# A change to a kernel

A Trainium2 kernel in Tile. Each change is traced through the code before it is run; then its result is given, and at the end why.

## The inputs

From the reference program:

~~~python
D_MODEL = 2048
BATCH = 1
SEQ = 512
DEPTH = 1
CHUNK = 64
PLE_DIM = 256
EPS = 1e-6
ATT_HEAD_DIM = 64
ATT_WIDTH = D_MODEL // 2
ATT_HEADS = ATT_WIDTH // ATT_HEAD_DIM
BAND_CHUNKS = 9
MAX_REL_DIST = 256
GLA_HEADS = 4
GLA_WIDTH = D_MODEL // 2
GLA_DV = GLA_WIDTH // GLA_HEADS
GLA_KEY_WIDTH = GLA_WIDTH // 2
GLA_DK = GLA_KEY_WIDTH // GLA_HEADS
GLA_GATE_RANK = 16
GLA_GATE_TAU = 16.0
MIX_WIDTH = ATT_WIDTH + GLA_WIDTH
IN_SPLITS = (ATT_WIDTH, ATT_WIDTH, ATT_WIDTH,
             GLA_KEY_WIDTH, GLA_KEY_WIDTH,
             GLA_WIDTH, GLA_WIDTH,
             GLA_GATE_RANK)
IN_PROJ_WIDTH = sum(IN_SPLITS)
D_FF = 5632
CONV_WIDTH = 3
kernel_name = "hybrid_chunked_attn_gla_convffn_ple"
_drawn_inputs = setup_inputs
def setup_inputs(seed: int = 0) -> dict:
    key = jax.random.key(seed)
    ks = jax.random.split(key, 20)
    f32 = jnp.float32
    def nrm(k, shape, scale):
        return jax.random.normal(k, shape, f32) * scale
    def gain(k, shape):
        return 1.0 + 0.05 * jax.random.normal(k, shape, f32)
    return {
        "x": nrm(ks[0], (BATCH, SEQ, D_MODEL), 1.0),
        "p": nrm(ks[1], (DEPTH, BATCH, SEQ, PLE_DIM), 1.0),
        "norm_mix_w": gain(ks[2], (DEPTH, D_MODEL)),
        "w_in": nrm(ks[3], (DEPTH, D_MODEL, IN_PROJ_WIDTH), D_MODEL ** -0.5),
        "att_rel_bias": nrm(ks[4], (DEPTH, ATT_HEADS, 2 * MAX_REL_DIST + 1), 0.3),
        "w_gla_gate_up": nrm(ks[5], (DEPTH, GLA_GATE_RANK, GLA_KEY_WIDTH), GLA_GATE_RANK ** -0.5),
        "b_gla_gate": nrm(ks[6], (DEPTH, GLA_KEY_WIDTH), 0.5),
        "gla_norm_w": gain(ks[7], (DEPTH, GLA_DV)),
        "w_out": nrm(ks[8], (DEPTH, MIX_WIDTH, D_MODEL), MIX_WIDTH ** -0.5),
        "norm_ffn_w": gain(ks[9], (DEPTH, D_MODEL)),
        "w_ffn_up": nrm(ks[10], (DEPTH, D_MODEL, 2 * D_FF), D_MODEL ** -0.5),
        "w_ffn_conv": nrm(ks[11], (DEPTH, CONV_WIDTH, 2 * D_FF), CONV_WIDTH ** -0.5),
        "b_ffn_conv": nrm(ks[12], (DEPTH, 2 * D_FF), 0.02),
        "w_ffn_down": nrm(ks[13], (DEPTH, D_FF, D_MODEL), D_FF ** -0.5),
        "norm_ple_w": gain(ks[14], (DEPTH, D_MODEL)),
        "w_ple_gate": nrm(ks[15], (DEPTH, D_MODEL, D_MODEL), D_MODEL ** -0.5),
        "w_ple_proj": nrm(ks[16], (DEPTH, PLE_DIM, D_MODEL), PLE_DIM ** -0.5),
        "final_norm_w": gain(ks[17], (D_MODEL,)),
    }
def setup_inputs(seed=0):
    import zlib
    import numpy as np
    out = dict(_drawn_inputs(seed))
    spreads = {}
    factors = {'gla_norm_w': 2.707, 'b_ffn_conv': 4.21, 'norm_ple_w': 21.289, 'att_rel_bias': 3.219}
    for name, (base, spread) in spreads.items():
        noise = np.random.default_rng([zlib.crc32(name.encode()), seed]).standard_normal(out[name].shape)
        drawn = base * np.exp(spread * noise) if base else spread * noise
        out[name] = __import__('jax').numpy.asarray(drawn.astype(out[name].dtype))
    for name, factor in factors.items():
        out[name] = (out[name] * factor).astype(out[name].dtype)
    return out
~~~

## The kernel

This version passes the check below. Parts that the changes do not touch are left out, as marked.

~~~python
from contextlib import ExitStack
import concourse.bass as bass
import concourse.tile as tile
from concourse import mybir
from concourse.masks import make_identity
from concourse._compat import with_exitstack
F32 = mybir.dt.float32
F32R = mybir.dt.float32r
I32 = mybir.dt.int32
AF = mybir.ActivationFunctionType
ALU = mybir.AluOpType
P = 128
T = 512
D = 2048
KD = D // P
CHUNK = 64
NCH = T // CHUNK
TT = T // P
EPS = 1e-6
DFF = 5632
FB = DFF // P
CHUNKS = (16, 14, 14)
TAU = 16.0
NEG = -1.0e30
OPS = ("R11", "R21", "R22", "N1", "T3", "N2", "T4")
PRODUCTS = {"P1": ("L11", "R11", "A"), "P2": ("L12", "R21", "B"), "P6": ("S2", "N2", "A"), "P5": ("S1", "N1", "C"),
            "P7": ("S3", "T3", "A"), "P3": ("S4", "R22", "C"), "P4": ("L22", "T4", "A"),
            "PP": ("L11", None, None)}
PLAIN = ("P1", "P2", "P6", "P5", "P7", "P3", "P4")
HALVES = ("P1", "P2", "P6", "P7", "P4", "P5", "P3")
RINGS = {"wr": ("r0", "r1", "r2"), "wh": ("h0", "h1", "h2"), "wl": ("l0", "l1", "l2")}
FRONT_RINGS = {"u": ("u0", "u1"), "c": ("c0",), "x": ("r6",)}
BACK_RINGS = {"u": ("u2", "u3", "u0", "u1"), "c": ("c1", "c2", "c0"), "x": ("x0", "x1")}
PAIR_TAGS = ("r3", "r4", "r5", "r6", "r7", "u0", "u1", "c0")
LATE = ("c1", "x0", "x1", "u2", "u3", "c2", "r8")
@with_exitstack
def encoder_block(ctx: ExitStack, tc: tile.TileContext, A, out):
    nc = tc.nc
    PSUM = bass.MemoryType.PSUM
    cp = ctx.enter_context(tc.tile_pool(name="const", bufs=1))
    tp = ctx.enter_context(tc.tile_pool(name="tmp", bufs=1))
    pg = ctx.enter_context(tc.tile_pool(name="pages", bufs=1))
    dp = ctx.enter_context(tc.tile_pool(name="dram", bufs=1, space=bass.MemoryType.DRAM))
    hctx = ExitStack()
    hp = hctx.enter_context(tc.tile_pool(name="h", bufs=1))
    pctx = ExitStack()
    pm = pctx.enter_context(tc.tile_pool(name="pm", bufs=4, space=PSUM))
    pa = pctx.enter_context(tc.tile_pool(name="pa", bufs=4, space=PSUM))
    class InOrder:
        def __init__(self, engine):
            self.engine, self.on = engine, False
        def __getattr__(self, name):
            f = getattr(self.engine, name)
            def call(*args, **kw):
                ins = f(*args, **kw)
                if self.on:
                    tc.keep_in_program_order(ins)
                return ins
            return call
    vec, act, ten = InOrder(nc.vector), InOrder(nc.scalar), InOrder(nc.tensor)
    ident = cp.tile([P, P], F32, name="ident")
    make_identity(nc, ident)
    ones = cp.tile([P, P], F32, name="ones")
    nc.gpsimd.memset(ones, 1.0)
    epst = cp.tile([P, 1], F32, name="epst")
    nc.gpsimd.memset(epst, EPS)
    warm = cp.tile([P, 1], F32, name="warm")
    nc.scalar.activation(warm, ones[:, 0:1], AF.Copy)
    pw = pa.tile([P, T], F32, tag="aux", name="pw")
    for _ in range(11):
        nc.tensor.matmul(pw[:, :P], ones, ones, start=True, stop=True)
    acc = cp.tile([P, T], F32, name="acc")
    rb = cp.tile([P, T], F32, name="rb")
    rtok = cp.tile([P, TT], F32, name="rtok")
    cw = cp.tile([P, 2 * FB, 4], F32, name="cw")
    counts = {}
    rings = dict(RINGS)
    def use_rings(new):
        rings.update(new)
        for ring in new:
            counts[ring] = 0
    def page(ring, name, dt=F32, shape=(P, 1024)):
        tags = rings[ring]
        i = counts.get(ring, 0)
        counts[ring] = i + 1
        tag = tags[i % len(tags)]
        return page_pool(tag).tile(list(shape), dt, tag=tag, name=name)
    late = []
    def page_pool(tag):
        return late[0] if tag in LATE else pg
    aux = [lambda name: pa.tile([P, T], F32, tag="aux", name=name)]
    def psum_mm(name):
        return pm.tile([P, T], F32, tag="mm", name=name)
    def psum_aux(name):
        return aux[0](name)
# ... lines 96 to 108 left out
    def mm3(po, whi, wlo, act, start, stop):
        nc.tensor.matmul(po, whi, act[:, 0, :], start=start, stop=False)
        nc.tensor.matmul(po, whi, act[:, 1, :], start=False, stop=False)
        nc.tensor.matmul(po, wlo, act[:, 0, :], start=False, stop=stop)
    def proj(po, srcs, acts, name, order=None):
        nk = len(acts)
        order = list(order or range(nk))
        per = 8
        tiles = {}
        for i, kt in enumerate(order):
            h = kt // per
            if h not in tiles:
                tiles[h] = srcs[h] if isinstance(srcs[h], tuple) else wtile(srcs[h], f"{name}_{h}")
            hi, lo = tiles[h]
            o = (kt % per) * P
            mm3(po, hi[:, o:o + P], lo[:, o:o + P], acts[kt], i == 0, i == nk - 1)
    def split(dst, src):
        nc.scalar.activation(dst[:, 0, :], src, AF.Copy)
        nc.vector.tensor_tensor(dst[:, 1, :], src, dst[:, 0, :].bitcast(F32), ALU.subtract)
    def split_scaled(dst, src, col):
        nc.scalar.activation(dst[:, 0, :], src, AF.Copy, scale=col)
        nc.vector.scalar_tensor_tensor(dst[:, 1, :], src, col, dst[:, 0, :].bitcast(F32), ALU.mult, ALU.subtract)
    def sq_acc(src, first, cl=slice(0, T)):
        if first:
            act.activation(acc[:, cl], src, AF.Square)
        else:
            s = tp.tile([P, T], F32, tag="sq", name="sq")[:, cl]
            act.activation(s, src, AF.Square)
            vec.tensor_tensor(acc[:, cl], acc[:, cl], s, ALU.add)
    def rstd_tok(parts, n, dst):
# ... lines 139 to 144 left out
        w = tp.tile([P, 4 * TT], F32, tag="tok", name="tok", bufs=2)
# ... lines 146 to 152 left out
    def rstd_bc(rt):
        nt = rt.shape[1]
        dg = tp.tile([P, T], F32, tag="dg", name="dg")
        for t in range(nt):
            vec.tensor_scalar(dg[:, t * P:(t + 1) * P], ident, rt[:, t:t + 1], None, ALU.mult)
        pb = psum_aux("pb")[:, :nt * P]
        ten.matmul(pb, ones, dg[:, :nt * P], start=True, stop=True)
        return pb
    def rstd_wide(sumsq, n, dst, a):
        c = sumsq.shape[1]
        ms = psum_aux("msw")[:, :c]
        ten.matmul(ms, ones, sumsq, start=True, stop=True)
        act.activation(dst, ms, AF.Ln, scale=1.0 / n, bias=epst)
        t = tp.tile([P, T], F32, tag="dg", name="nwt")[:, :c]
        vec.tensor_scalar(a, ms, 1.0 / n, EPS, ALU.mult, ALU.add)
        act.activation(dst, dst, AF.Exp, scale=-0.5)
        vec.tensor_tensor(t, dst, dst, ALU.mult)
        vec.scalar_tensor_tensor(t, t, -0.5, a, ALU.mult, ALU.mult)
        vec.scalar_tensor_tensor(dst, t, 1.5, dst, ALU.add, ALU.mult)
    def slot(i, name, dt=F32R):
        return hp.tile([P, 2, T], dt, tag=f"h{i}", name=name)
    pairs = [pg.tile([P, 2, T], F32, tag=t, name=f"pair_{t}") for t in PAIR_TAGS]
    def xslot(i, name):
        return pairs[i % 8][:, i // 8, :]
    cols = cp.tile([P, 4 * KD + 6], F32, name="cols")
    nmix, nffn, nple, nfin = (cols[:, i * KD:(i + 1) * KD] for i in range(4))
# ... lines 179 to 181 left out
    def load_input(kt):
        if kt == 0:
            nc.sync.dma_start(cols, A["cols"])
        xt = xslot(kt, f"x0_{kt}")
        nc.sync.dma_start(xt, A["x"][kt])
        h = slot(kt, f"h1_{kt}")
        split_scaled(h, xt, nmix[:, kt:kt + 1])
        h1.append(h)
        return xt
    def vproj(src, c, evict, first=False, between=None, then=None):
        ps = [psum_mm(f"v{c}_{t}") for t in range(TT)]
        for kp in range(KD // 2):
# ... lines 194 to 206 left out
            for j in range(2):
# ... lines 208 to 210 left out
                for t in range(TT):
# ... lines 212 to 214 left out
                    nc.tensor.matmul(ps[t], h1[kt][:, 1, sl], wh, start=False, stop=kt == KD - 1)
        if then is not None:
            then()
        for t in range(TT):
            nc.scalar.activation(evict(t), ps[t], AF.Copy, scale=rtok[:, t:t + 1])
    def first_stats():
        rstd_tok([acc], D, rtok)
        nc.scalar.activation(rb, rstd_bc(rtok), AF.Copy)
    xa, xb = [], []
    def scratch(name, shape):
        return dp.tile(list(shape), F32, name=name)
    def operand_scratch(name, kb):
        n = (min(4, kb), kb - 4)
        return {(op, g): dp.tile([P, n[g] * 256], F32, name=f"{name}_{op}{g}") for op in OPS for g in range(2)}
    def store_operand(xd, op, k, src):
        c = k % 4 * 256
        nc.sync.dma_start(xd[op, k // 4][:, c:c + 256], src)
    def store_pair(xd, k, a, b, t=None):
        t = (page("x", "tp") if t is None else t).rearrange("p (o t) -> p o t", o=4)
        a0, a1, b0, b1 = a[:, 0:256], a[:, 256:512], b[:, 0:256], b[:, 256:512]
        ops = dict(R11=a0, R21=b0, R22=b1, N1=t[:, 0, :], T3=t[:, 1, :], N2=t[:, 2, :], T4=t[:, 3, :])
        def store(*names):
            for op in names if xd else ():
                store_operand(xd, op, k, ops[op])
        store("R11", "R21", "R22")
        vec.tensor_tensor(ops["N1"], a0, a1, ALU.subtract)
        store("N1")
        vec.tensor_tensor(ops["T3"], b1, a1, ALU.subtract)
        store("T3")
        vec.scalar_tensor_tensor(ops["N2"], ops["N1"], -1.0, b1, ALU.mult, ALU.subtract)
        store("N2")
        vec.scalar_tensor_tensor(ops["T4"], ops["N2"], -1.0, b0, ALU.mult, ALU.subtract)
        store("T4")
        return ops
    X_TAGS = [(op, g) for op in ("R11", "R21", "N2", "N1", "T3", "R22", "T4") for g in range(2)]
    def xtile(op, g, name, dt=F32R):
        pool = xa[0] if X_TAGS.index((op, g)) < 6 else xb[0]
        return pool.tile([P, 2, 1024], dt, tag=f"{op}{g}", name=name)
    mixd = operand_scratch("mix", 8)
    ppd = scratch("ppd", (8, 2, P, T))
    nbank = [0]
    aux_tags = ["b4", "b5", "b6", "b7"]
    def aux_bank(name):
        nbank[0] += 1
        return pp_.tile([P, T], F32, tag=aux_tags[nbank[0] % len(aux_tags)], name=name)
    class Stage:
        def __init__(self, name, units, kb, xd, weights, after, sums, edge, last=PLAIN, begin=None, begin_at=0,
                     chained=False, pace=None, late=(), single=False):
            self.name, self.kb, self.xd, self.weights, self.after = name, kb, xd, weights, after
            self.begin, self.begin_at, self.pace, self.late = begin, begin_at, pace, late
            self.chained, self.tail, self.quarter = chained, [None, None], None
            self.n = (4, kb - 4 - 2 * chained)
            self.x = {}
            n = len(units)
            self.units = [Unit(self, u, last if i >= n - 2 else PLAIN, edge if i < 2 or i >= n - 2 else sums)
                          for i, u in enumerate(units)]
            for i in range(n):
                self.units[i].pos = i
            if single:
                self.groups = [[u] for u in self.units]
                return
            self.units[0].first = True
            for i in range(2):
                self.units[i].head = i
                self.units[n - 2 + i].last = i
            self.groups = [self.units[:2]] + [[u] for u in self.units[2:-2]] + [self.units[-2:]]
        def load(self, op, g):
            w = self.n[g] * 256
            t = xtile(op, g, f"{self.name}_{op}{g}")
            self.x[op, g] = t
            nc.sync.dma_start(t[:, 1, :w].bitcast(F32), self.xd[op, g][:, :w])
        def split(self, op, g, body=True, tails=(0, 1)):
            w = self.n[g] * 256
            t = self.x[op, g]
            raw = t[:, 1, :w]
            if body:
                act.activation(t[:, 0, :w], raw.bitcast(F32), AF.Copy)
                vec.tensor_tensor(raw, raw.bitcast(F32), t[:, 0, :w].bitcast(F32), ALU.subtract)
            if self.chained and g == 1:
                for i in tails:
                    c, src = slice(512 + 256 * i, 768 + 256 * i), self.tail[i][op]
                    act.activation(t[:, 0, c], src, AF.Copy)
                    vec.tensor_tensor(t[:, 1, c], src, t[:, 0, c].bitcast(F32), ALU.subtract)
    NEEDS = {"dma": ("L11", "L12", "S1", "S2*", "S3", "L22"), "dve": ("L11", "L12", "L21", "L22", "S1*", "S2*"),
             "s3": ("L11", "L12", "L21", "L22", "S1*", "S2*")}
    class Unit:
        def __init__(self, stage, u, order, sums):
            self.stage, self.u, self.order, self.sums = stage, u, order, sums
            self.first, self.head, self.last = False, None, None
            self.w, self.tag = {}, {}
            if sums == "dma":
                self.uses = dict(L11=2, L12=2, S1=2, S2=2, S3=1, L22=1)
                self.made = {"S2", "S4"}
            else:
                self.uses = dict(L11=3, L12=2, S1=2, S2=2, L21=2, L22=2)
                self.made = {"S1", "S2", "S3", "S4"}
            self.parts = dict(C11=2, C12=2, C22=2, C21=1)
            self.have = set()
            self.left = dict(A=4, B=1, C=2)
            self.o = None
            self.banks = {}
    free = [f"r{i}" for i in (3, 4, 5)]
    wanted = []
    def raw_page(unit, name):
        unit.tag[name] = free.pop(0)
        t = page_pool(unit.tag[name]).tile([P, 1024], F32, tag=unit.tag[name], name=name.lower())
        unit.w[name] = t
        return t
    def made_page(unit, name):
        wanted.remove((unit, name + "*"))
        return raw_page(unit, name)
# ... lines 326 to 344 left out
    def used(unit, name):
        unit.uses[name] -= 1
        if unit.uses[name] == 0:
            free.append(unit.tag[name])
            issue()
# ... lines 350 to 376 left out
    def prep(i, own=None):
        prep_low(prep_high(i, own))
# ... lines 379 to 381 left out
        unit, prod = steps[i]
# ... lines 383 to 398 left out
        unit.w[prod] = hi, lo
        return unit, key, hi[:, :n], lo[:, :n], raw[:, :n]
    def prep_low(p):
        if p:
            unit, key, hi, lo, raw = p
            vec.tensor_tensor(lo, raw, hi.bitcast(F32), ALU.subtract)
            used(unit, key)
    banks = [f"b{i}" for i in range(3)]
    def bank(name):
        tag = banks.pop(0)
        return tag, pp_.tile([P, T], F32, tag=tag, name=name)
    def product(unit, prod, at=None, between=None):
        if prod == "PP":
            return embedding(unit)
# ... lines 413 to 428 left out
    def collect(unit, prod):
# ... lines 430 to 433 left out
        t = t[:, 0:256]
        unit.left[b] -= 1
        if unit.left[b] == 0:
            banks.append(tag)
        if unit.o is None:
            unit.o = page("u", "u").rearrange("p (s t) -> p s t", s=2)
        quarter, sign = {"P1": ("C11", 1), "P2": ("C11", 1), "P6": ("C12", 1), "P5": ("C22", -1),
                         "P7": ("C22", -1), "P3": ("C12", 1), "P4": ("C21", -1)}[prod]
        s, h = int(quarter[1]) - 1, int(quarter[2]) - 1
        dst = unit.o[:, s, 256 * h:256 * h + 256]
# ... lines 444 to 448 left out
        unit.parts[quarter] -= 1
        if unit.last is not None and unit.stage.quarter and unit.parts[quarter] == 0:
            unit.stage.quarter(unit, quarter)
    x_in = A["x"].rearrange("(s m) p t -> m p s t", s=2)
    streams = [x_in] + [scratch(f"x{i}d", (8, P, 2, T)) for i in range(1, 4)]
    h2d, h3d = operand_scratch("h2", 8), operand_scratch("h3", 8)
    gd = [operand_scratch(f"g{i}", n // 2) for i, n in enumerate(CHUNKS)]
    x3d = scratch("x3d", (8, P, 2, T))
    def load_x(src, unit):
        unit.xs = page("c", "xs").rearrange("p (s t) -> p s t", s=2)
        nc.sync.dma_start(unit.xs, src[unit.u])
    def residual(dst, unit):
        vec.tensor_tensor(unit.xs, unit.o, unit.xs, ALU.add)
        nc.sync.dma_start(dst[unit.u], unit.xs)
    def squares(unit, at, c=slice(0, T)):
        def square(s):
            if unit.first and s == 0:
                act.activation(acc[:, c], unit.xs[:, s, c], AF.Square)
            else:
                sqt[unit, s] = tp.tile([P, T], F32, tag="sq", name="sq")[:, c]
                act.activation(sqt[unit, s], unit.xs[:, s, c], AF.Square)
        def add(s):
            if (unit, s) in sqt:
                vec.tensor_tensor(acc[:, c], acc[:, c], sqt[unit, s], ALU.add)
        return [(at + i, k, lambda f=f, s=s: f(s)) for i, k, f, s in ((0, 2, square, 0), (1, 1, add, 0), (1, 2, square, 1),
                                                                      (2, 1, add, 1))]
    sqt = {}
    def weighted(col, unit):
        m = unit.u
        for s in range(2):
            act.activation(unit.o[:, s, :], unit.xs[:, s, :], AF.Copy, scale=col[:, m + 8 * s:m + 8 * s + 1])
    def last_quarter(nxt, col):
        def quarter(unit, name):
            m, s, h = unit.u, int(name[1]) - 1, int(name[2]) - 1
            c = slice(256 * h, 256 * h + 256)
            a0, a1, b0, b1 = (unit.o[:, i // 2, 256 * (i % 2):256 * (i % 2) + 256] for i in range(4))
            if name == "C11":
                t = page("x", "tp").rearrange("p (o t) -> p o t", o=4)
                nxt().tail[unit.last] = dict(R11=a0, R21=b0, R22=b1, N1=t[:, 0, :], T3=t[:, 1, :], N2=t[:, 2, :], T4=t[:, 3, :])
            t = nxt().tail[unit.last]
            def add():
                vec.tensor_tensor(unit.xs[:, s, c], unit.o[:, s, c], unit.xs[:, s, c], ALU.add)
            def scale():
                act.activation(unit.o[:, s, c], unit.xs[:, s, c], AF.Copy, scale=col[:, m + 8 * s:m + 8 * s + 1])
            def parts():
                if name == "C12":
                    vec.tensor_tensor(t["N1"], a0, a1, ALU.subtract)
                    vec.scalar_tensor_tensor(t["N2"], t["N1"], -1.0, b1, ALU.mult, ALU.subtract)
                    vec.tensor_tensor(t["T3"], b1, a1, ALU.subtract)
                if name == "C21":
                    vec.scalar_tensor_tensor(t["T4"], t["N2"], -1.0, b0, ALU.mult, ALU.subtract)
            agenda[now[0] + 1] += [(1, add), (2, scale)]
            agenda[now[0] + 2].append((1, parts))
        return quarter
    def after_norm(dst, xd, col):
        def after(unit):
            if unit.last is not None:
                return [(1, 0, lambda: nc.sync.dma_start(dst[unit.u], unit.xs))] + squares(unit, 6 + unit.last * 2)
            return [(0, 1, lambda: residual(dst, unit)), (1, 2, lambda: weighted(col, unit)),
                    (2, 1, lambda: store_pair(xd, unit.u, unit.o[:, 0, :], unit.o[:, 1, :]))] + squares(unit, 3)
        return after
    def after_add(dst):
        return lambda unit: [({0: 2, 1: 8}.get(unit.head, 0), 1, lambda: residual(dst, unit))]
    rb2 = rb[:, None, :].broadcast_to([P, 2, T])
    held = {}
    def after_up(unit):
        f = unit.u
        def scale():
            vec.tensor_tensor(unit.o, unit.o, rb2, ALU.mult)
            unit.c = page("c", "cv").rearrange("p (s t) -> p s t", s=2)
        def tap(s, j):
            blk = s * FB + f
            u, c = unit.o[:, s, :], unit.c[:, s, :]
            if j == 2:
                act.activation(c, u, AF.Identity, scale=cw[:, blk, 2:3], bias=cw[:, blk, 3:4])
            else:
                d = 2 - j
                vec.scalar_tensor_tensor(c[:, d:], u[:, :T - d], cw[:, blk, j:j + 1], c[:, d:], ALU.mult, ALU.add)
        def gate():
            g = unit.c[:, 1, :]
            vec.tensor_tensor(g, unit.c[:, 0, :], g, ALU.mult)
        def join():
            ci, k, second = unit.slot
            if second:
                store_pair(gd[ci], k, held[0], unit.c[:, 1, :])
            else:
                held[0] = unit.c[:, 1, :]
# ... lines 536 to 538 left out
    def load_gate(unit):
        load_x(streams[3], unit)
        unit.pp = page("x", "ppl").rearrange("p (s t) -> p s t", s=2)
        nc.sync.dma_start(unit.pp, ppd[unit.u].rearrange("s p t -> p s t"))
    def after_gate(unit):
        o, xs = unit.o, unit.xs
        return [(0, 1, lambda: vec.tensor_tensor(o, o, rb2, ALU.mult)),
                (0, 2, lambda: act.activation(o, o, AF.Sigmoid)),
                (1, 1, lambda: vec.tensor_tensor(o, o, unit.pp, ALU.mult)),
                (2, 1, lambda: vec.tensor_tensor(xs, xs, o, ALU.add)),
                (3, 0, lambda: nc.sync.dma_start(x3d[unit.u], xs))] + squares(unit, 2)
    blk2 = lambda w: lambda m, q: w[m + 8 * (q[1] == "2"), int(q[2]) - 1]
    stages = [Stage("wo", list(range(8)), 8, mixd, blk2(A["w_out"]), after_norm(streams[1], h2d, nffn), "s3", "dma",
                    begin=lambda u: load_x(streams[0], u), begin_at=6, chained=True)]
    order, f0, slots = [], 0, {}
    for ci, n in enumerate(CHUNKS):
        for k in range(n // 2):
            for second in range(2):
                f = f0 + k + second * n // 2
                order.append(f)
                slots[f] = (ci, k, second)
        f0 += n
    stages.append(Stage("up", order, 8, h2d, lambda f, q: A["w_up"][f + FB * (q[1] == "2"), int(q[2]) - 1], after_up,
                        "dma", "dma", chained=True, pace=(22, 5.8), late={-3: 2, -2: 6, -1: 12}))
    stages[0].quarter = last_quarter(lambda: stages[4], nffn)
    for u in stages[1].units:
        u.slot = slots[u.u]
    h1d = operand_scratch("h1", 8)
    vad, ond = scratch("vad", (8, P, TT, P)), scratch("ond", (4, P, 2, T))
    ps_, early = [], []
    def product3(po, hi, lo, x, first, last):
        ten.matmul(po, hi, x[:, 0, :], start=first, stop=False)
        ten.matmul(po, hi, x[:, 1, :], start=False, stop=False)
        ten.matmul(po, lo, x[:, 0, :], start=False, stop=last)
    def embedding(unit):
        hi, lo = unit.w["PP"]
        for i in range(4):
            if i % 2 == 0:
                o = (early[0].tile([P, 1024], F32, tag="pp_o", name="pp_o", bufs=4) if unit.u < 2 else
                     pg.tile([P, 1024], F32, tag="u1", name="pp_o") if (unit.u, i) == (3, 0) else page("c", "pp_o"))
# ... lines 579 to 587 left out
    TILES = ((3,), (2,), (1, 0))
    att = []
    ypair = []
    def attend(unit):
        b, M = unit.u, {}
        o = unit.o
        def tile_(name, cols, dt=F32, tag=None, bufs=1):
            return att[0].tile([P, cols], dt, tag=tag or name, name=name, bufs=bufs)
        def load_e():
            for s in range(2):
                nc.sync.dma_start(bias[:, s, :], A["bias"][2 * b + s])
        def mask():
            vec.memset(bias[0:64, :, T - CHUNK:T], NEG)
        def load_v():
            M["V"] = tile_("va", T).rearrange("p (k v) -> p k v", k=TT)
            nc.sync.dma_start(M["V"], vad[b])
        def high():
            for n in ("Q", "Kh", "Kl"):
                for s in range(2):
                    M[n, s] = tile_(f"{n}{s}", T, F32R)
            for s in range(2):
                a = slice(s * 64, s * 64 + 64)
                act.activation(M["Q", s][a], o[a, 0, :], AF.Copy, scale=0.125)
                for r in (a, slice(64 - s * 64, 128 - s * 64)):
                    act.activation(M["Kh", s][r], o[a, 1, :], AF.Copy)
        def low():
            for s in range(2):
                a, z = slice(s * 64, s * 64 + 64), slice(64 - s * 64, 128 - s * 64)
                vec.scalar_tensor_tensor(M["Q", s][z], o[a, 0, :], 0.125, M["Q", s][a].bitcast(F32), ALU.mult, ALU.subtract)
                for r in (a, z):
                    vec.tensor_tensor(M["Kl", s][r], o[a, 1, :], M["Kh", s][a].bitcast(F32), ALU.subtract)
        def scores(h):
            for s in range(2):
                psc = M["psc", s, h] = psum_aux("psc")
                for i, qt in enumerate(TILES[h]):
                    w = slice(256 * i, 256 * i + max(P * (qt + 1), 256))
                    nn = w.stop - w.start
                    ql = M["Q", s][:, qt * P:(qt + 1) * P]
                    ten.matmul(psc[:, w], ql, M["Kh", s][:, :nn], start=True, stop=False)
                    ten.matmul(psc[:, w], ql, M["Kl", s][:, :nn], start=False, stop=True)
        def soft(h):
            t, at = tile_("sc", 1024, bufs=2), 0
            for s in range(2):
                for i, qt in enumerate(TILES[h]):
                    n = P * (qt + 1)
                    sc = M["sc", s, qt] = t[:, at:at + n]
                    mx = M["mx", s, qt] = tile_("mx", 4, bufs=8)
                    at += n
                    vec.tensor_tensor_reduce(sc, M["psc", s, h][:, 256 * i:256 * i + n], bias[:, s, T - n:T], 1.0, -3.0e38,
                                             ALU.add, ALU.max, mx[:, 0:1])
                    vec.tensor_scalar(mx[:, 1:2], mx[:, 0:1], -1.0, None, ALU.mult)
                    act.activation(sc, sc, AF.Exp, bias=mx[:, 1:2], accum_out=mx[:, 2:3])
        def normal(h):
            for s in range(2):
                for qt in TILES[h]:
                    sc, mx = M["sc", s, qt], M["mx", s, qt]
                    vec.reciprocal(mx[:, 3:4], mx[:, 2:3])
                    vec.tensor_scalar(sc, sc, mx[:, 3:4], None, ALU.mult)
        def turn(h):
            for s in range(2):
                ptr = M["ptr", s] = psum_aux("ptr")
                for i, qt in enumerate(TILES[h]):
                    for kt in range(qt + 1):
                        ten.transpose(ptr[:, (2 * i + kt) * P:(2 * i + kt + 1) * P], M["sc", s, qt][:, kt * P:(kt + 1) * P], ident)
        def evict(h):
            n = 3 * P if h else T
            M["PT"] = tile_("PT", 2 * T).rearrange("p (s t) -> p s t", s=2)
            for s in range(2):
                act.activation(M["PT"][:, s, :n], M["ptr", s][:, :n], AF.Copy)
        def values(h):
            if h == 0:
                M["y"] = pp_.tile([P, T], F32, tag="b3", name="py")
            for i, qt in enumerate(TILES[h]):
                for kt in range(qt + 1):
                    for s in range(2):
                        o = (2 * i + kt) * P
                        ten.matmul(M["y"][s * 64:(s + 1) * 64, qt * P:(qt + 1) * P], M["V"][:, kt, s * 64:(s + 1) * 64],
                                   M["PT"][:, s, o:o + P], start=kt == 0, stop=kt == qt)
        def result():
            if b % 2 == 0:
                ypair[:] = [page("c", "yp").rearrange("p (s t) -> p s t", s=2)]
            act.activation(ypair[0][:, b % 2, :], M["y"], AF.Copy)
        items = [(2, 0, load_e), (2, 2, high), (3, 1, low), (4, 1, mask), (5, 0, load_v), (11, 1, result)]
        if b % 2:
            items.append((12, 1, lambda: store_pair(mixd, b // 2, ypair[0][:, 0, :], ypair[0][:, 1, :])))
        for h in range(3):
            items += [(t + h, k, lambda f=f, h=h: f(h)) for t, k, f in (
# ... lines 675 to 677 left out
    def after_gates(unit):
        g, M = unit.u - 8, {}
        def load():
            M["on"] = page("x" if g == 0 else "c", "on").rearrange("p (s t) -> p s t", s=2)
            nc.sync.dma_start(M["on"], ond[g])
        def times():
            vec.tensor_tensor(unit.o, unit.o, M["on"], ALU.mult)
        def pair():
            ops = store_pair(mixd if g < 2 else None, 4 + g, unit.o[:, 0, :], unit.o[:, 1, :])
            if g >= 2:
                tails[g - 2] = ops
        return [(0, 0, load), (0, 1, lambda: act.activation(unit.o, unit.o, AF.Silu)), (0, 2, times), (0, 3, pair)]
    def front_weights(u, q):
        j = {"1": u, "2": 8 + u}[q[1]] if u < 8 else 24 + 2 * (u - 8) + (q[1] == "2")
        return A["w_blk"][j, int(q[2]) - 1]
    front = Stage("in", list(range(12)), 8, h1d, front_weights, lambda u: (attend if u.u < 8 else after_gates)(u), "dma",
                  "dma", single=True)
    embed = [Stage("pp", us, 8, None, lambda u, q: A["w_ple_proj"][u], lambda u: [], "dma", "dma", single=True)
             for us in ([0, 1], [2, 3])]
    for u in embed[0].units + embed[1].units:
        u.order, u.uses, u.made = ("PP",), dict(L11=1), set()
    mids = streams[1:3] + [scratch("x2d_", (8, P, 2, T)), streams[3]]
    for ci, n in enumerate(CHUNKS):
        stages.append(Stage(f"dn{ci}", list(range(8)), n // 2, gd[ci], blk2(A[f"w_dn{ci}"]),
                            after_add(mids[ci + 1]) if ci < 2 else after_norm(streams[3], h3d, nple),
                            "dve", "dma", begin=lambda u, s=mids[ci]: load_x(s, u), begin_at=0 if ci else 8, late={}))
    stages.append(Stage("pg", list(range(8)), 8, h3d, blk2(A["w_ple_gate"]), after_gate, "dma", "dma", last=HALVES,
                        begin=load_gate, begin_at=9, chained=True, pace=(15, 5.3), late={}))
    stages[4].quarter = last_quarter(lambda: stages[8], nple)
    stages[0].tail = tails
    stages[:0] = [embed[0], front, embed[1]]
    wo = stages[3]
    units = [u for st in stages for u in st.units]
    steps = []
    base = {}
    for st in stages:
        for group in st.groups:
            base[group[0]] = base[group[-1]] = len(steps)
            steps += [(u, p) for p in group[0].order for u in group]
            for u in group:
                u.paired = len(group) > 1
            need = [[(u, name) for name in (NEEDS[u.sums] if u.stage not in embed else ("L11",))] for u in group]
            wanted += [e for es in zip(*need) for e in es]
    agenda = [[] for _ in range(len(steps) + 60)]
    now = [0]
    for a, b in zip(stages[3:], stages[4:]):
        i0 = base[a.units[-1]]
        for n, p in enumerate(PLAIN):
            op = PRODUCTS[p][1]
            for g in range(2):
                start = 2 * n + 2 + g
                if g and b.chained:
                    start = max(start, 5)
                at = 2 * n + (11 if g else 8)
                if g and b.chained and op in ("R21", "T4"):
                    at = max(at, 15)
                agenda[i0 + start].append((0, lambda b=b, op=op, g=g: b.load(op, g)))
                agenda[i0 + at].append((3, lambda b=b, op=op, g=g: b.split(op, g)))
    i0 = base[front.units[-1]]
    for n, op in enumerate(("T3", "R22", "T4")):
        for g in range(2):
            agenda[n + g * (n == 2)].append((3, lambda op=op, g=g: front.split(op, g)))
    for n, p in enumerate(PLAIN):
        op = PRODUCTS[p][1]
        for g in range(2):
            kept = (op, g) == ("N1", 1)
            agenda[i0 + (9 if kept else n + 1)].append((0, lambda op=op, g=g: wo.load(op, g)))
            agenda[i0 + (11 if kept else n + 4)].append((3, lambda op=op, g=g: wo.split(op, g, True, (0,) if g else ())))
        at, k = ((8, 1), (8, 1), (9, 1), (12, 1), (11, 3), (12, 3), (13, 3))[n]
        agenda[i0 + at].append((k, lambda op=op: wo.split(op, 1, False, (1,))))
    def embedding_load(raw):
        nc.sync.dma_start(raw.rearrange("p (k t) -> p k t", k=2), A["p"].rearrange("k p t -> p k t"))
        return raw
    def embedding_split(raw, t):
        ps_[:] = [t.rearrange("p h (k t) -> p k h t", k=2)]
        act.activation(t[:, 0, :], raw, AF.Copy)
        vec.tensor_tensor(t[:, 1, :], raw, t[:, 0, :].bitcast(F32), ALU.subtract)
    raws = {}
    agenda[i0 + 2].append((0, lambda: raws.update(p=embedding_load(pg.tile([P, 1024], F32, tag="u0", name="pT")))))
    agenda[i0 + 6].append((1, lambda: embedding_split(raws["p"], xtile("N1", 1, "ps"))))
    def attention_done():
        actx.close()
        late.append(ctx.enter_context(tc.tile_pool(name="late", bufs=1, side="right", reuse_waits="tile")))
        use_rings(BACK_RINGS)
        banks.append("b3")
        free.extend(("r6", "r7", "r8"))
        issue()
        nc.sync.dma_start(cw, A["conv"])
    def more_banks():
        aux_tags[:] = ["b6", "b7"]
        banks.extend(("b4", "b5"))
    agenda[base[front.units[7]] + 7 + 12].append((5, attention_done))
    agenda[i0 + 9].append((0, more_banks))
    for st in stages:
        for group in st.groups:
            for n, u in enumerate(group):
                if st.begin:
                    wait = st.begin_at + 9 * n * (st.name == "dn0") if u.head is not None else 2 * n * (u.last is not None)
                    if st.pace and len(group) == 1:
                        wait = int(st.pace[0] + st.pace[1] * u.pos) - 5 - base[u] + base[st.units[0]]
                    if st.name == "dn0" and u.pos == 2:
                        wait = 5
                    agenda[base[u] + n + wait].append((0, lambda u=u: u.stage.begin(u)))
    EARLY = {-10: (-3, "R21", 1), -7: (-2, "N2", 0), -6: (-1, "N2", 1)}
    x3 = {}
    out2 = out.rearrange("(s m) p t -> m p s t", s=2)
    lo_half, hi_half = slice(0, 256), slice(256, T)
    def reload(i):
        t = xtile(("R11", "R21")[i // 2], i % 2, "x3", F32)
        for j in range(2):
            m = 2 * i + j
            if m < 6:
                x3[m] = t[:, j, :].rearrange("p (s t) -> p s t", s=2)
                nc.sync.dma_start(x3[m], x3d[m])
    def weigh(m):
        for s in range(2):
            act.activation(x3[m][:, s, :], x3[m][:, s, :], AF.Copy, scale=nfin[:, m + 8 * s:m + 8 * s + 1])
    sq_page = {}
    both = slice(0, 2)
    def spare(name):
        tag = free.pop(0)
        return page_pool(tag).tile([P, 1024], F32, tag=tag, name=name)
    def times_norm(unit, s, c):
        o = unit.o[:, s, c]
        r = rb[:, None, c].broadcast_to([P, 2, 256]) if isinstance(s, slice) else rb[:, c]
        vec.tensor_tensor(o, o, r, ALU.mult)
        act.activation(o, o, AF.Sigmoid)
    def add_gated(unit, s, c):
        o, xs = unit.o[:, s, c], unit.xs[:, s, c]
        vec.tensor_tensor(o, o, unit.pp[:, s, c], ALU.mult)
        vec.tensor_tensor(xs, xs, o, ALU.add)
        if unit not in sq_page:
            sq_page[unit] = spare("q").rearrange("p (s t) -> p s t", s=2)
        act.activation(sq_page[unit][:, s, c], xs, AF.Square)
# ... lines 812 to 817 left out
    def mean_square(c):
        n = (c.stop - c.start) // P
        ms = psum_aux("ms")
        for t in range(n):
            ten.matmul(ms[:, t:t + 1], acc[:, c.start + t * P:c.start + t * P + P], ones[:, 0:1], start=True, stop=True)
        return ms[:, :n]
    def rstd_begin(ms):
        n = ms.shape[1]
        w = tp.tile([P, 4 * TT], F32, tag="tok", name="tok", bufs=2)
        vec.tensor_scalar(w[:, 0:n], ms, 1.0 / D, EPS, ALU.mult, ALU.add)
        act.activation(w[:, n:2 * n], w[:, 0:n], AF.Sqrt)
        return w[:, :4 * n]
    def rstd_end(w):
        n = w.shape[1] // 4
        a, y, t, r = (w[:, n * q:n * q + n] for q in range(4))
        vec.reciprocal(y, y)
        vec.tensor_tensor(t, y, y, ALU.mult)
        vec.scalar_tensor_tensor(t, t, -0.5, a, ALU.mult, ALU.mult)
        vec.scalar_tensor_tensor(r, t, 1.5, y, ALU.add, ALU.mult)
        return r
    norm = {}
    def norm_step(i):
        if i == 11:
            norm["ms"] = mean_square(slice(0, T))
        elif i == 12:
            norm["dg"] = tp.tile([P, T], F32, tag="dg", name="dg")
# ... lines 844 to 851 left out
    def norm_root():
        norm["w"] = rstd_begin(norm["ms"])
    vstage = {}
    def values_a(c, between=None, then=None):
        def place(t):
            vstage[c, t] = xslot(4 * c + t, "va")
            return vstage[c, t]
        vproj(A["w_v_a"], c, place, between=between, then=then)
        for t in range(TT):
            (nc.scalar if c else nc.sync).dma_start(vad[4 * c:4 * c + 4, :, t].rearrange("b p v -> p b v"),
                              vstage[c, t].rearrange("p (b v) -> p b v", b=4))
    shim = ctx.enter_context(tc.tile_pool(name="shim", bufs=1, side="right")).tile([P, 240], F32, tag="shim", name="shim")
    nc.gpsimd.memset(shim, 0.0)
    with ExitStack() as mix:
        vp = mix.enter_context(tc.tile_pool(name="v", bufs=1, side="right"))
        with ExitStack() as gctx:
            gp = gctx.enter_context(tc.tile_pool(name="gla", bufs=1, side="right"))
            reset = gp.tile([P, T], F32, name="reset")
            nc.gpsimd.memset(reset, 1.0)
            nc.gpsimd.memset(reset.rearrange("p (c j) -> p c j", j=CHUNK)[:, :, 0:1], 0.0)
            causal = gp.tile([P, P], I32, name="causal")
# ... lines 873 to 875 left out
            for i in range(2):
                t = gp.tile([P, T], F32, name=f"attnT{i}")
                nc.gpsimd.memset(t, 0.0)
                attn_t.append(t)
            V = vp.tile([P, TT, 1024], F32, tag="V", name="Vg")
            def input_pair(k):
                for i in (k, k + 8):
                    x = xslot(i, "")
                    vec.scalar_tensor_tensor(x, x, nmix[:, i:i + 1], rb, ALU.mult, ALU.mult)
                store_pair(h1d, k, xslot(k, ""), xslot(k + 8, ""), gp.tile([P, 1024], F32, tag="tp", name="tp", bufs=2))
            for c in range(2):
                vproj(A["w_v_g"], c, lambda t: V[:, t, c * T:(c + 1) * T], c == 0, input_pair if c else None)
            up2 = gp.tile([P, T], F32, name="up2")[0:32]
# ... lines 889 to 902 left out
            lr = gp.tile([P, T], F32, name="lr")[0:32]
            nc.vector.tensor_tensor(lr, plr[0:32, :], rb[0:32, :], ALU.mult)
            def gt(name, tag, bufs=1, cols=T):
                return gp.tile([P, cols], F32, tag=tag, name=name, bufs=bufs)
# ... lines 907 to 952 left out
            def gla_core(hd, eb, en, dd, dec2):
# ... lines 954 to 976 left out
                S = [None] * TT
# ... lines 978 to 988 left out
                for vb in range(2):
                    po = psum_aux("po")
                    for t in range(TT):
                        sl = slice(t * P, (t + 1) * P)
                        c0 = hd * 256 + vb * P
                        nc.tensor.matmul(po[:, sl], V[:, t, c0:c0 + P], at[:, sl], start=True, stop=t == 0)
                        if t > 0:
                            nc.tensor.matmul(po[:, sl], S[t][:, vb * P:(vb + 1) * P], eb2[:, sl], start=False, stop=True)
# ... lines 997 to 1000 left out
                    else:
                        s3 = tp.tile([P, T], F32, tag="sq", name="s3")
                        nc.scalar.activation(s3, ov, AF.Square)
                        nc.vector.tensor_tensor(s2, s2, s3, ALU.add)
                    o.append(ov)
                rg = gt("rg", "rg")
# ... lines 1007 to 1011 left out
            for hd in range(1, 4):
                nxt = gla_proj(hd)
                gla_core(hd - 1, *st)
                st = nxt
            values_a(0)
            gla_core(3, *st)
    xa.append(ctx.enter_context(tc.tile_pool(name="xa", bufs=1, side="right", reuse_waits="tile")))
    X0 = [(op, g) for op in ("R11", "R21", "N2") for g in range(2)]
    for op, g in X0:
        front.load(op, g)
    ectx = ExitStack()
    early.append(ectx.enter_context(tc.tile_pool(name="early", bufs=1, side="right", reuse_waits="tile")))
    raws["p"] = embedding_load(early[0].tile([P, 1024], F32, tag="pT", name="pT"))
    def operand_step(kp):
        if kp > 1:
            front.split(*X0[kp - 2])
        if kp == 3:
            embedding_split(raws["p"], early[0].tile([P, 2, 1024], F32R, tag="ps", name="ps"))
            issue()
    def operands_left():
        hctx.close()
        xb.append(ctx.enter_context(tc.tile_pool(name="xb", bufs=1, reuse_waits="tile")))
        pad = xb[0].tile([P, 8], F32, tag="pad", name="pad")
        nc.gpsimd.memset(pad, 0.0)
        for op in ("N1", "T3", "R22", "T4"):
            for g in range(2):
                front.load(op, g)
        free.extend(("r0", "r1", "r2"))
        issue()
        prep(0)
        prep(1)
        for g in range(2):
            front.split("N1", g)
    values_a(1, operand_step, operands_left)
    pctx.close()
    pp_ = ctx.enter_context(tc.tile_pool(name="banks", bufs=1, space=PSUM, reuse_waits="tile"))
    aux[0] = aux_bank
    actx = ExitStack()
    def open_attention():
        ectx.close()
        att.append(actx.enter_context(tc.tile_pool(name="att", bufs=1, side="right", reuse_waits="tile")))
    agenda[2].append((0, open_attention))
    use_rings(FRONT_RINGS)
    bias = pg.tile([P, 2, T], F32, tag="r7", name="bias")
    for e in (vec, act, ten):
        e.on = True
    for i, (unit, prod) in enumerate(steps[:-4]):
# ... lines 1059 to 1061 left out
        for k, f in todo:
            if k == 0:
                f()
        coming = prep_high(i + 2) if i < len(steps) - 5 else None
        for k, f in todo:
            if k == 1:
# ... lines 1068 to 1070 left out
        for k, f in todo:
            if k > 1:
                f()
        if st.chained and st is not wo:
            norm_step(i - base[st.units[0]])
        if i == len(steps) - 5:
            add_gated(units[-2], both, lo_half)
        if i - len(steps) in EARLY:
            p, op, g = EARLY[i - len(steps)]
            t = xtile(op, g, "last")
            prep(len(steps) + p, (t[:, 0, :], t[:, 1, :]))
        collect(unit, prod)
        if st.chained and st is not wo and unit.head is not None and i == base[unit] + 11:
            norm_root()
        if st is stages[-1] and unit.last is not None:
            if prod == "P4" and unit is units[-2]:
                times_norm(unit, both, lo_half)
        elif prod == unit.order[-1]:
            begin = i + 1
            if st.pace:
                begin = max(begin, base[st.units[0]] + int(st.pace[0] + st.pace[1] * unit.pos))
            if unit.pos - len(st.units) in st.late:
                begin += st.late[unit.pos - len(st.units)]
            for at, k, f in st.after(unit):
                agenda[begin + at].append((k, f))
    def sum_squares(c, parts, ms=None, done=True):
        first = ms is None
        if first:
            ms = psum_aux("ms")[:, :256]
        for n, q in enumerate(parts):
            ten.matmul(ms, ones, q, start=first and n == 0, stop=done and n == len(parts) - 1)
        return ms
    def root_begin(ms):
        w = spare("root").rearrange("p (q t) -> p q t", q=4)
        vec.tensor_scalar(w[:, 0], ms, 1.0 / D, EPS, ALU.mult, ALU.add)
        act.activation(w[:, 1], w[:, 0], AF.Sqrt)
        return w
    def root_end(w):
        a, y, t, r = (w[:, q] for q in range(4))
        vec.reciprocal(y, y)
        vec.tensor_tensor(t, y, y, ALU.mult)
        vec.scalar_tensor_tensor(t, t, -0.5, a, ALU.mult, ALU.mult)
        vec.scalar_tensor_tensor(r, t, 1.5, y, ALU.add, ALU.mult)
        return r
    def finish(c, r, ms):
        for m in ms:
            t = x3[m][:, :, c]
            vec.tensor_tensor(t, t, r[:, None, :].broadcast_to([P, 2, 256]), ALU.mult)
            (nc.sync if m % 2 else nc.scalar).dma_start(out2[m][:, :, c], t)
    u6, u7 = units[-2:]
    x3[6], x3[7] = u6.xs, u7.xs
    def weigh_part(unit, ss, c):
        for s in ss:
            m = unit.u + 8 * s
            act.activation(unit.xs[:, s, c], unit.xs[:, s, c], AF.Copy, scale=nfin[:, m:m + 1])
# ... lines 1126 to 1169 left out
def _blocks(w):
    import numpy as np
    k, m = w.shape
    return np.ascontiguousarray(w.reshape(k // 1024, 8, P, m // P, P).transpose(3, 0, 2, 1, 4).reshape(m // P, k // 1024, P, 1024))
def _vblocks(w):
    import numpy as np
    return np.ascontiguousarray(w.reshape(KD // 2, 2, P, 2, T).transpose(3, 0, 2, 1, 4).reshape(2, KD // 2, P, 1024))
# ... lines 1177 to 1200 left out
    for ci, n in enumerate(CHUNKS):
# ... lines 1202 to 1207 left out
def kernel(**inputs):
# ... lines 1209 to 1213 left out
    A = {}
    for n, a in arrays.items():
        A[n] = nc.dram_tensor("in_" + n, a.shape, mybir.dt.from_np(a.dtype), kind="ExternalInput").ap()
    out = nc.dram_tensor("out_0", (KD, P, T), F32, kind="ExternalOutput").ap()
# ... lines 1218 to 1223 left out
~~~

## The check

Each version is built for the chip and then run in the instruction-level simulator with its race detector on. The run must end, and the outputs must be finite and agree with the reference within bounds. A version can fail by a data race, a semaphore race, a deadlock, NaN or inf, wrong values, a read of memory that it has not written, or a refusal by the build. The simulator fills memory that was never written with NaN and refuses most reads of bytes that still belong to an earlier tile. Tile gives a tile its slot at its first write; tiles of one tag take their slots in the order in which the code first writes them, while other ready work may be reordered; a deadlock over slots is found when the kernel is built.

## Change 1, to the kernel above

~~~diff
--- before.py
+++ after.py
@@ -548,7 +548,7 @@
                 (2, 1, lambda: vec.tensor_tensor(xs, xs, o, ALU.add)),
                 (3, 0, lambda: nc.sync.dma_start(x3d[unit.u], xs))] + squares(unit, 2)
     blk2 = lambda w: lambda m, q: w[m + 8 * (q[1] == "2"), int(q[2]) - 1]
-    stages = [Stage("wo", list(range(8)), 8, mixd, blk2(A["w_out"]), after_norm(streams[1], h2d, nffn), "s3", "dma",
+    stages = [Stage("wo", list(range(8)), 8, mixd, blk2(A["w_out"]), after_norm(streams[1], h2d, nffn), "s3", "dma", last=HALVES,
                     begin=lambda u: load_x(streams[0], u), begin_at=6, chained=True)]
     order, f0, slots = [], 0, {}
     for ci, n in enumerate(CHUNKS):
@@ -700,7 +700,8 @@
     for ci, n in enumerate(CHUNKS):
         stages.append(Stage(f"dn{ci}", list(range(8)), n // 2, gd[ci], blk2(A[f"w_dn{ci}"]),
                             after_add(mids[ci + 1]) if ci < 2 else after_norm(streams[3], h3d, nple),
-                            "dve", "dma", begin=lambda u, s=mids[ci]: load_x(s, u), begin_at=0 if ci else 8, late={}))
+                            "dve", "dma", last=HALVES if ci == 2 else PLAIN,
+                            begin=lambda u, s=mids[ci]: load_x(s, u), begin_at=0 if ci else 8, late={}))
     stages.append(Stage("pg", list(range(8)), 8, h3d, blk2(A["w_ple_gate"]), after_gate, "dma", "dma", last=HALVES,
                         begin=load_gate, begin_at=9, chained=True, pace=(15, 5.3), late={}))
     stages[4].quarter = last_quarter(lambda: stages[8], nple)
@@ -722,14 +723,16 @@
     now = [0]
     for a, b in zip(stages[3:], stages[4:]):
         i0 = base[a.units[-1]]
+        order = a.units[-1].order
         for n, p in enumerate(PLAIN):
             op = PRODUCTS[p][1]
+            left = 2 * order.index(p) + 2
             for g in range(2):
-                start = 2 * n + 2 + g
+                start = left + g
                 if g and b.chained:
                     start = max(start, 5)
-                at = 2 * n + (11 if g else 8)
-                if g and b.chained and op in ("R21", "T4"):
+                at = max(2 * n + (11 if g else 8), left + 3)
+                if g and b.chained and op in (("T4", "R21") if order is PLAIN else ("N2",)):
                     at = max(at, 15)
                 agenda[i0 + start].append((0, lambda b=b, op=op, g=g: b.load(op, g)))
                 agenda[i0 + at].append((3, lambda b=b, op=op, g=g: b.split(op, g)))
@@ -1045,6 +1048,8 @@
     values_a(1, operand_step, operands_left)
     pctx.close()
     pp_ = ctx.enter_context(tc.tile_pool(name="banks", bufs=1, space=PSUM, reuse_waits="tile"))
+    for t in range(4):
+        pp_.tile([P, T], F32, tag=f"b{t}", name="unused")
     aux[0] = aux_bank
     actx = ExitStack()
     def open_attention():
~~~

### Trace

1. The hunks, in order.
 - Hunk 1: `Stage("wo", ...)` gets `last=HALVES`, so its last two units (u6, u7) run their products in another order. Touched: PSUM banks A, B, C of those units, `unit.o`, the weight pages and the `quarter` callbacks.
 - Hunk 2: the `dn2` stage gets `last=HALVES`; `dn0` and `dn1` keep `PLAIN`.
 - Hunk 3: in the loop over consecutive stages, `left = 2 * order.index(p) + 2` sets the agenda step of each operand load, and the split steps change. The operand tiles of pools `xa` and `xb` are touched. The deferral to step 15 goes to `("T4", "R21")` under PLAIN, else to `("N2",)`.
 - Hunk 4: four `pp_` tiles with tags `b0` to `b3`, named "unused", are created and never accessed.

2. Hunk 1, the step list. `steps += [(u, p) for p in group[0].order for u in group]` with HALVES = P1, P2, P6, P7, P4, P5, P3 gives, relative to i0 = `base[u6]`: P1 at 0/1, P2 at 2/3, P6 at 4/5, P7 at 6/7, P4 at 8/9, P5 at 10/11, P3 at 12/13 (u6/u7). Under PLAIN they were P1 0/1, P2 2/3, P6 4/5, P5 6/7, P7 8/9, P3 10/11, P4 12/13.

3. Do the weights of those units suit the new order? The edge units have `sums` "dma", whose needs are L11, L12, S1, S2*, S3, L22. P6 uses S2, P7 uses S3, P4 uses L22, P5 uses S1, and P3 uses S4, which is in `made`. The bodies of `issue`, `make` and `prep_high` are left out. The `pg` stage already pairs `last=HALVES` with edge "dma", so the combination of order and uses is the one its last pair has: L11=2, L12=2, S1=2, S2=2, S3=1, L22=1. No printed line contradicts it.

4. Do the banks close? `left` is A=4 (P1, P6, P7, P4), B=1 (P2), C=2 (P5, P3). A is returned after P4 at 8/9, B after P2, C after P3. Each bank still receives the same set of products. In HALVES, C opens at 10, after A of u6 closed at 8, so a pair never needs more banks than under PLAIN. The start flags sit in the left-out part of `product`.

5. When do the quarters complete? `parts` is C11=2, C12=2, C22=2, C21=1, and `collect` maps P1, P2 to C11; P6, P3 to C12; P5, P7 to C22; P4 to C21. `unit.parts[quarter] -= 1` and `unit.parts[quarter] == 0` then call `unit.stage.quarter(unit, quarter)`. For u6:
 - PLAIN: C11 at 2, C22 at 8, C12 at 10, C21 at 12.
 - HALVES: C11 at 2, C21 at 8, C22 at 10, C12 at 12.
 C21 has moved from last to second.

6. Question: does `last_quarter` tolerate C21 before C12? Both changed stages have it: `stages[0].quarter = last_quarter(lambda: stages[4], nffn)` for `wo`, and `stages[4].quarter = last_quarter(lambda: stages[8], nple)`, executed before the three stages are put in front, for `dn2`. No hunk edits the function. Its `parts` closure does:
 - for C12: `vec.tensor_tensor(t["N1"], a0, a1, ...)`, then `vec.scalar_tensor_tensor(t["N2"], t["N1"], -1.0, b1, ...)`, then T3;
 - for C21: `vec.scalar_tensor_tensor(t["T4"], t["N2"], -1.0, b0, ...)`.
 So T4 reads N2, and the only write of N2 for this pair is the C12 branch.

7. The agenda by hand, u6 of `wo`: `agenda[now[0] + 2].append((1, parts))`. C21 calls at 8, so T4 is issued at i0 + 10. C12 calls at 12, so N1 and N2 are issued at i0 + 14. For u7, T4 is at 11 and N2 at 15. Under PLAIN, N2 came at 12 and T4 at 14, the right way round. If left-out lines delay `collect` by some steps, both shift equally and the four-step distance remains. `vec` keeps program order because `e.on = True`, so VectorE cannot run N2 first either.

8. What do the N2 bytes hold at that moment? The tail page is `t = page("x", "tp")`, taken when C11 completes, with N1, T3, N2, T4 in four 256-column slices. Before i0 + 10 nothing writes this tile: the C11 and C22 calls only append `add`, `scale` and an empty `parts`. The T4 instruction is therefore the tile's first access and first write, and its input `t["N2"]` lies in another, unwritten slice of the same tile.

9. Which slot is it? After `use_rings(BACK_RINGS)` the "x" ring is x0, x1 with count 0. The middle units 2 to 5 of `wo` take x0, x1, x0, x1 through `store_pair`. The tails of u6 and u7 then take x0 and x1 again. The N2 slice thus still holds bytes from the page of unit 4 or unit 5, belonging to an earlier tile. The simulator refuses such a read. The data has no owner under this tile's name.

10. Does hunk 3 cover this? For `a` = wo, order is HALVES: R21 has left 4 and its split for g=1 is now at 13, T4 has n=6 and splits at 23, N2 (n=2) splits at 15. Step 15 with kind 3 follows u7's N2 write at 15 with kind 1. The split schedule accounts for N2 appearing late, but T4's computation at 10/11 is in `last_quarter`, not here.

11. Loads in hunk 3: N1 (P5, index 5) at left 12, T3 (P7, index 3) at 8, R22 (P3, index 6) at 14, T4 (P4, index 4) at 10. Each load follows the last use of that operand by u7 (11, 7, 13, 9). The N1 splits are `max(14, 15)` = 15 and 17, one step or more after the loads at 12 and 13. These loads hold no new hazard. The rebinding of `order` occurs after the `up` stage already took the list.

12. `squares` and the store in `after_norm`: `begin` = i + 1 after P3 (13 and 14). The last `add` runs at 13/14 and the store of `unit.xs` is at `begin + 1` = 14/15, so the xs data is complete by then.

13. Hunk 4: the four tiles have no write, so they take no slot. b0 to b7 are eight [P, 512] F32 tiles of 2 KiB, the eight banks the Trainium skill gives per partition. Nothing is added to the budget.

14. Weighing: the one fault is certain on every schedule. The first T4 of the `wo` tails reads N2 before anything writes it in that page, and `dn2` repeats it later. The values would also be wrong, but the unwritten read comes first. The forecast is a refused read of another tile's bytes.

Verdict before the run: it reads memory that it has not written, or goes out of bounds (chance of passing: 3 in 100).

### Result

The version read memory that it had not written, or went out of bounds.

~~~text
RuntimeError: Attempt to read data for sbuf tensor tp_8366 (id: 964) accessed memory that's potentially conflicting with
  - tp_8081 (line 87, id: 937)
~~~

## Trying a fix

Steps 6 to 9 found it: `tp_8366` (id 964) is a tail page whose N2 slice T4 reads unwritten, and `tp_8081` (id 937, line 87) is likely a middle unit's earlier page in that slot. T4 must follow N2 under both orders.

~~~diff
--- before.py
+++ after.py
@@ -496,5 +496,5 @@
                     vec.scalar_tensor_tensor(t["N2"], t["N1"], -1.0, b1, ALU.mult, ALU.subtract)
                     vec.tensor_tensor(t["T3"], b1, a1, ALU.subtract)
-                if name == "C21":
+                if name == ("C12" if unit.order is HALVES else "C21"):
                     vec.scalar_tensor_tensor(t["T4"], t["N2"], -1.0, b0, ALU.mult, ALU.subtract)
             agenda[now[0] + 1] += [(1, add), (2, scale)]
~~~

Under HALVES the C12 call now writes N1, N2, T3 and then T4 at i0 + 14 and i0 + 15, with b0 final since step 10; PLAIN is unchanged. The T4 split at 23 still follows. Both changed stages share this closure, so one line mends both. No tile or bank is added. The main risk is a race or wrong value that the early refusal hid, in left-out code; the build itself already passed. Chance of passing: 88 in 100.

The patched version passed the check.

The pass confirms that T4 issued after N2 removes the refused read with both HALVES tails kept; no chip ran the patched version. It cures the fault: T4 moves to the C12 call, PLAIN keeps its old place, and b0, which T4 also reads, is final by then. Nothing of the change is given up, and no other printed place shows the slip. The stage pairs and hunks 3 and 4 were not tested alone.

## Why change 1 failed

The deciding rule comes from the code and the simulator's check: a slice must be written before it is read, and program order on VectorE only fixes whichever order the callbacks issue. In the passing kernel PLAIN protected these lines, since C12 completed at 10 and C21 at 12, so N2 at 12 preceded T4 at 14. A chip would be harmed too: by the code, T4 would be formed from stale bytes, and P4 of the next stage would use it (not run).

The trace in hindsight. The forecast was right, by the right cause. Steps 6 to 8 decided it. Step 9 is false in "The middle units 2 to 5 of `wo` take x0, x1, x0, x1" and in the tails taking "x0 and x1 again": `attention_done` runs 19 steps after the start of front unit 7, and gate units 9 to 11 call `store_pair` after that, taking x0, x1, x0. By that count units 2 to 5 get x1, x0, x1, x0, and the tails x1, x0. The earlier owners, units 4 and 5, stay right. The result bears out step 9's refused read. Step 3 leaned on the left-out `issue`, `make` and `prep_high`; the pass of the patched version with HALVES kept supports it.

To carry over. When a change reorders products whose completion triggers callbacks, recompute the completion order of the output quarters and check that each callback's operands are still written before it reads them, earlier in the same callback or by one that now runs earlier.
